# A change to a kernel

A Trainium2 kernel in raw Bass. Each change is traced through the code before it is run; then its result is given, and at the end why.

## The inputs

From the reference program:

~~~python
D_MODEL = 1024
BATCH = 1
SEQ = 1024
DEPTH = 1
POOL_WIDTH = D_MODEL // 2
POOL_GROUPS = 4
POOL_GROUP_DIM = POOL_WIDTH // POOL_GROUPS
POOL_WINDOWS = (2, 4, 8, 16)
N_HEADS = 8
HEAD_DIM = 64
ATTN_WIDTH = N_HEADS * HEAD_DIM
KV_DIM = HEAD_DIM
IDX_HEADS = 8
IDX_DIM = 64
TOPK_MAX = 256
ROPE_THETA = 500000.0
ROT_DIM = HEAD_DIM // 4
Q_BLOCK = 128
EPS = 1e-6
IN_SIZES = (
    POOL_WIDTH,
    POOL_WIDTH,
    ATTN_WIDTH,
    KV_DIM,
    KV_DIM,
    ATTN_WIDTH,
    IDX_HEADS * IDX_DIM,
    IDX_DIM,
    IDX_HEADS,
    D_MODEL,
    D_MODEL,
)
IN_WIDTH = 2 * POOL_WIDTH + 2 * ATTN_WIDTH + 2 * KV_DIM + IDX_HEADS * IDX_DIM + IDX_DIM + IDX_HEADS + 2 * D_MODEL
kernel_name = "hybrid_pool_dsa_gated_block"
_drawn_inputs = setup_inputs
def setup_inputs(seed: int = 0) -> dict:
    key = jax.random.key(seed)
    ks = jax.random.split(key, 16)
    f32 = jnp.float32
    x = jax.random.normal(ks[0], (BATCH, SEQ, D_MODEL), f32)
    c = jax.random.normal(ks[1], (BATCH, D_MODEL), f32)
    offsets = jax.random.randint(ks[2], (BATCH, 1), 0, 1024, dtype=jnp.int32)
    positions = offsets + jnp.arange(SEQ, dtype=jnp.int32)[None, :]
    w_ada = jax.random.normal(ks[3], (DEPTH, D_MODEL, 3 * D_MODEL), f32) * (0.5 * D_MODEL ** -0.5)
    b_ada = jax.random.normal(ks[4], (DEPTH, 3 * D_MODEL), f32) * 0.02
    norm_gain = 1.0 + 0.02 * jax.random.normal(ks[5], (DEPTH, D_MODEL), f32)
    w_in = jax.random.normal(ks[6], (DEPTH, D_MODEL, IN_WIDTH), f32) * D_MODEL ** -0.5
    w_pool_group = jax.random.normal(ks[7], (DEPTH, POOL_GROUPS, POOL_GROUP_DIM, POOL_GROUP_DIM), f32) * POOL_GROUP_DIM ** -0.5
    pool_scale = 1.0 + 0.02 * jax.random.normal(ks[8], (DEPTH, POOL_WIDTH), f32)
    q_norm_gain = 1.0 + 0.02 * jax.random.normal(ks[9], (DEPTH, HEAD_DIM), f32)
    k_norm_gain = 1.0 + 0.02 * jax.random.normal(ks[10], (DEPTH, HEAD_DIM), f32)
    w_branch_a = jax.random.normal(ks[11], (DEPTH, POOL_WIDTH, D_MODEL), f32) * POOL_WIDTH ** -0.5
    w_branch_b = jax.random.normal(ks[12], (DEPTH, ATTN_WIDTH, D_MODEL), f32) * ATTN_WIDTH ** -0.5
    w_out = jax.random.normal(ks[13], (DEPTH, D_MODEL, D_MODEL), f32) * D_MODEL ** -0.5
    return {"x": x, "c": c, "positions": positions, "w_ada": w_ada, "b_ada": b_ada,
            "norm_gain": norm_gain, "w_in": w_in, "w_pool_group": w_pool_group,
            "pool_scale": pool_scale, "q_norm_gain": q_norm_gain, "k_norm_gain": k_norm_gain,
            "w_branch_a": w_branch_a, "w_branch_b": w_branch_b, "w_out": w_out}
def setup_inputs(seed=0):
    import zlib
    import numpy as np
    out = dict(_drawn_inputs(seed))
    spreads = {}
    factors = {'b_ada': 6.435,
     'norm_gain': 8.0,
     'pool_scale': 8.0,
     'q_norm_gain': 8.0,
     'k_norm_gain': 8.0}
    for name, (base, spread) in spreads.items():
        noise = np.random.default_rng([zlib.crc32(name.encode()), seed]).standard_normal(out[name].shape)
        drawn = base * np.exp(spread * noise) if base else spread * noise
        out[name] = __import__('jax').numpy.asarray(drawn.astype(out[name].dtype))
    for name, factor in factors.items():
        out[name] = (out[name] * factor).astype(out[name].dtype)
    return out
~~~

## The kernel

This version passes the check below. Parts that the changes do not touch are left out, as marked.

~~~python
from contextlib import ExitStack
import numpy as np
import concourse.bass as bass
from concourse import mybir
F32, F32R, BF16, I32, U8 = (mybir.dt.float32, mybir.dt.float32r, mybir.dt.bfloat16, mybir.dt.int32, mybir.dt.uint8)
ACT, ALU, AX = mybir.ActivationFunctionType, mybir.AluOpType, mybir.AxisListType
P = 128
D = 1024
L = 1024
NT = L // P
KD = D // P
HALF = 512
H, HD = 8, 64
ROT = HD // 4
NF = ROT // 2
THETA = 500000.0
TOPK = min(256, L // 4)
FREE_BLOCKS = TOPK // P
NSEL = NT - FREE_BLOCKS
EPS = 1e-6
GROUPS = 4
KA = 512 // P
CW = 256
IDX_SCALE = float(H ** -0.5 * HD ** -0.5)
ATT_SCALE = float(HD ** -0.5)
MAGIC = 12582912.0
TWO_PI = (6.28125, 0.0019340515136718750, 1.2556416e-06)
# ... lines 28 to 31 left out
KR_KI, KR_WI, KR_K, KR_V, KR_W = 0, 64, 72, 136, 200
# ... lines 33 to 38 left out
def hybrid_layer(nc, x, c, positions, w_ada, b_ada, norm_gain, w_in, w_pool_group, pool_scale,
# ... lines 40 to 43 left out
    def cols(src, first, kt=KD):
# ... lines 45 to 65 left out
    for i in range(4):
        add(("wb", i), cols(w_branch_b, CW * i, KA))
# ... lines 68 to 73 stand in the diff
    for n, (ci, _) in enumerate(pieces):
# ... lines 75 to 90 left out
        Q_STEP[H * (b - 1) + 3], Q_STEP[H * (b - 1) + 5] = (b, 0), (b, 1)
# ... lines 92 to 101 stand in the diff
    for i in range(2):
        pp_uses += [("zb", i, t) for t in range(NT)]
# ... lines 104 to 114 left out
    PP_HT = len(pp_uses)
    pp_bank = [n % 2 for n in range(PP_HT)]
# ... lines 117 to 137 left out
    pp_at = {use: n for n, use in enumerate(pp_uses)}
    pp_prev, pp_done, pp_sig = [], [], []
    last_in, na, nv, full = {}, 0, 0, 0
    for n, use in enumerate(pp_uses):
# ... lines 142 to 144 left out
        by_dve = not by_act or use[0] == "yb"
# ... lines 146 to 151 stand in the diff
        name = [k for k, v in name_of.items() if v == ci][0]
# ... lines 153 to 178 left out
    pt_at, pt_done, na, nv = {}, [], 0, 0
    for n, (key, who) in enumerate(pt_uses):
        pt_at[key] = n
# ... lines 182 to 188 left out
    ps_at, ps_done, na, nv = {}, [], 0, 0
    for n, (key, who) in enumerate(ps_uses):
        ps_at[key] = n
        na += who == "a"
# ... lines 193 to 199 stand in the diff
        def sb(name, shape, dt=F32):
            return alloc(ctx, name, shape, dt)
        def sem(name):
            return ctx.enter_context(nc.semaphore(name))
        ident = sb("ident", [P, P])
        ident_b = sb("ident_b", [P, P], BF16)
        prefix = sb("prefix", [P, L], BF16)
        diag_bias = sb("diag_bias", [P, P], BF16)
        ident_r = sb("ident_r", [P, P], F32R)
        ones = sb("ones", [P, P])
        col = sb("col", [P, 28])
        pos_col = sb("pos_col", [P, NT])
        gains = sb("gains", [P, 2 * HD])
        c_col = sb("c_col", [P, KD])
        c_silu = sb("c_silu", [P, KD])
        shift = sb("shift", [P, 2 * KD])
        gmul = sb("gmul", [P, KD])
        rot_c = sb("rot_c", [P, NT, ROT])
        rot_s = sb("rot_s", [P, NT, ROT])
        ssx, rx, nx = sb("ssx", [P, NT]), sb("rx", [P, NT]), sb("nx", [P, NT])
        ssq, rq, nq = sb("ssq", [P, NT * H]), sb("rq", [P, NT * H]), sb("nq", [P, NT * H])
# ... lines 221 to 233 left out
        w_hi, w_lo = sb("w_hi", [P, 2, KD, CW], F32R), sb("w_lo", [P, 2, KD, CW], F32R)
        def zone(kib, *tenants):
# ... lines 236 to 239 left out
            sb(f"zone_{kib}".replace(".", "_"), [P, int(kib * 256)])
# ... lines 241 to 247 stand in the diff
                q_stk=alloc(s, "q_stk", [P, H, 2 * HD], F32R), qT=alloc(s, "qT", [P, 2, H, P], F32R),
                prob=alloc(s, "prob", [P, 3, L]),
# ... lines 250 to 257 left out
        (h_raw, wg_raw, col_rows, pos_i, pos_f, gain_row, angle, turns, reduced, trig), score, (y_row, prob_3) = zone(
            16.5, tenants_start,
# ... lines 260 to 266 stand in the diff
                kr = alloc(k, "kr", [P, NT, KR_W])
# ... lines 268 to 273 left out
            qi = alloc(s, "qi", [P, NSEL, H * HD])
# ... lines 275 to 312 left out
        (x_in, xT, ada_acc, kv_hi, kv_lo), ta, tc = zone(70.5, tenants_first, tenants_a, tenants_c)
        q_all, qi, kiT, qi_stk, qiT, kr, kst, rel, zb_out, q_sq = ta
# ... lines 315 to 319 left out
        pp = [ctx.enter_context(nc.psum_tensor(f"pp{i}", [P, 512], F32)) for i in range(2)]
        pt = [ctx.enter_context(nc.psum_tensor(f"pt{i}", [P, 512], F32)) for i in range(2)]
        ps = [ctx.enter_context(nc.psum_tensor(f"ps{i}", [P, 1024], F32)) for i in range(2)]
        q_dram = nc.dram_tensor("q_spill", [L, H * HD], F32).ap()
        zb_dram = nc.dram_tensor("zb_spill", [L, H * HD], F32).ap()
        sga_dram = nc.dram_tensor("sga_spill", [D, L], F32).ap()
        sgb_dram = nc.dram_tensor("sgb_spill", [D, L], F32).ap()
# ... lines 327 to 334 stand in the diff
        w_hi_done, w_lo_done = sem("w_hi_done"), sem("w_lo_done")
# ... lines 336 to 344 stand in the diff
        var_ready = sem("var_ready")
# ... lines 346 to 375 left out
        def wait_out(eng, n):
            if OUT_HOME[n] == "pt":
                eng.wait_ge(pt_full, pt_at[("out", n)] + 1)
                return pt[pt_at[("out", n)] % 2]
            if OUT_HOME[n] == "pp":
                eng.wait_ge(pp_full, pp_sig[pp_at[("out", n)]])
# ... lines 382 to 392 stand in the diff
            sp.dma_start(col_rows[0:8, :], norm_gain.rearrange("a (r p) -> (a r) p", p=P)).then_inc(cols_in, 16)
            sp.dma_start(col_rows[8:12, :], pool_scale.rearrange("a (r p) -> (a r) p", p=P)).then_inc(cols_in, 16)
            sp.dma_start(col_rows[12:28, :], b_ada[:, 0:2 * D].rearrange("a (r p) -> (a r) p", p=P)).then_inc(cols_in, 16)
            sp.dma_start(pos_i[:], positions.rearrange("a (r p) -> (a r) p", p=P)).then_inc(cols_in, 16)
            sp.dma_start(gain_row[:, 0:HD], q_norm_gain).then_inc(rows_in, 16)
            sp.dma_start(gain_row[:, HD:2 * HD], k_norm_gain).then_inc(rows_in, 16)
            ada = w_ada.rearrange("(p k) n -> p k n", k=KD)
            def load_piece(n):
                ci, p = pieces[n]
                if n >= RAW:
                    sp.wait_ge(w_lo_done, n - RAW + 1)
                for src, first, width, to in chunks[ci][1]:
                    view = src.rearrange("(k p) n -> p k n", p=P)
                    sp.dma_start(w_raw[:, n % RAW, :, to:to + width],
# ... lines 407 to 426 stand in the diff
                m, f = UNITS[u]
                r = (2 * i + m) * P
                if n >= 4:
                    sp.wait_ge(ma_out[n % 4], 16 * (n // 4))
# ... lines 431 to 450 left out
            def load_z(b):
                if b >= 2:
                    sp.wait_ge(y_done, 2 * (b - 1))
                sp.dma_start(z_row[:, b % 2, :], zb_dram[b * P:(b + 1) * P, :]).then_inc(z_in[b % 2], 16)
            def load_x_row(n):
                i, t = n // NT, n % NT
                if n >= 4:
# ... lines 458 to 464 stand in the diff
                load_sga(n)
            load_piece(nxt)
            sp.wait_ge(pp_full, PP_HT)
            sp.wait_ge(q_spilled, 16 * NT)
# ... lines 469 to 520 left out
        def split_home(n):
            ci, p = pieces[n]
            width = sum(w for _, _, w, _ in chunks[ci][1])
            if ci == name_of["kv"]:
                return kv_hi[:, 4 * p:4 * p + 4, :], kv_lo[:, 4 * p:4 * p + 4, :], w_raw[:, n % RAW, :, 0:width]
            return (w_hi[:, slot(ci), 4 * p:4 * p + 4, 0:width], w_lo[:, slot(ci), 4 * p:4 * p + 4, 0:width],
                    w_raw[:, n % RAW, :, 0:width])
        def split_piece_hi(act, n):
            hi, _, raw = split_home(n)
            act.wait_ge(raw_in[n % RAW], raw_ready[n])
            nc.scalar.activation(hi, raw, ACT.Copy).then_inc(w_hi_done, 1)
        def split_piece_lo(pool, n):
            hi, lo, raw = split_home(n)
            pool.wait_ge(w_hi_done, n + 1)
            nc.gpsimd.tensor_tensor(lo, raw, hi.bitcast(F32), ALU.subtract).then_inc(w_lo_done, 1)
# ... lines 536 to 551 left out
        MERGE_AFTER = {HEADS + 5: 0, HEADS + 6: 1}
# ... lines 553 to 559 stand in the diff
        @block.tensor
        def _(pe):
            def pp_claim(use):
                n = pp_at[use]
                if pp_prev[n] is not None:
                    wait_done(pe, pp_done[pp_prev[n]], pp_free_a, pp_free_v)
                return pp[pp_bank[n]]
# ... lines 567 to 571 left out
            def ps_claim(key):
                n = ps_at[key]
                if n >= 2:
                    wait_done(pe, ps_done[n - 2], ps_free_a, ps_free_v)
                return ps[n % 2]
            def product(o, a_hi, a_lo, b_hi, b_lo, first, last):
                nc.tensor.matmul(o, a_hi, b_hi, start=first, stop=False)
                nc.tensor.matmul(o, a_hi, b_lo, start=False, stop=False)
# ... lines 580 to 588 stand in the diff
                o = pp_claim(use)
                s, tok, ch = slot(ci), slice(f * HALF, (f + 1) * HALF), slice(m * P, (m + 1) * P)
# ... lines 591 to 593 left out
                last.then_inc(pp_full, 1)
            def yb_transposes(b):
                pe.wait_ge(y_done, 2 * b + 2)
                o = pt_claim(("yb", b)) if b >= YB_PT else pp_claim(("yb", b))
# ... lines 598 to 604 stand in the diff
            nc.tensor.transpose(o[:, 32:32 + NT], pos_f[:], ident[0:NT, 0:NT]).then_inc(pt_full, 1)
            pe.wait_ge(rows_in, 32)
            o = pt_claim("gains")
            nc.tensor.matmul(o[:, 0:2 * HD], ones[0:1, :], gain_row[:], start=True, stop=True).then_inc(pt_full, 1)
# ... lines 609 to 662 stand in the diff
                for k in range(KD):
                    if first and k % 4 == 0:
# ... lines 665 to 677 stand in the diff
# ... lines 678 to 707 left out
                rows_tile("qi", i, t)
# ... lines 709 to 890 left out
            for i in range(4):
                ci = name_of[("wo", i)]
                pe.wait_ge(w_lo_done, pieces_through[ci])
                for t in range(NT):
# ... lines 895 to 898 left out
                    tok = slice(t * P, (t + 1) * P)
# ... lines 900 to 904 left out
        def _(act):
            for t in range(NT // 2):
                act.dma_start(x_in[:, t, :], x[t * P:(t + 1) * P, :]).then_inc(x_tile_in[t], 16)
            act.wait_ge(consts, 1)
# ... lines 909 to 914 stand in the diff
            def square(t):
                act.wait_ge(x_tile_in[t], 16)
                junk_x = (h_raw if t >= NT // 2 else xT)[:, 0:2, :].rearrange("p a q -> p (a q)")
                nc.scalar.activation(junk_x, x_in[:, t, :], ACT.Square, accum_out=ssx[:, t:t + 1]).then_inc(ssx_done, 1)
                act.drain()
            def sqrt_half(f):
# ... lines 921 to 955 stand in the diff
            def pooled_round(g):
                act.wait_ge(ua_used, g + 1)
                nc.scalar.activation(yT_hi[:, g, :], win[:, 0, :], ACT.Copy).then_inc(pooled_hi, 1)
            def yb_hi(b):
                o = pt_take(("yb", b)) if b >= YB_PT else pp_take(("yb", b))
# ... lines 961 to 992 stand in the diff
            def q_tile(i, t):
                o = pp_take(("q", i, t))
                nc.scalar.activation(q_all[:, t, i * CW:(i + 1) * CW], o[:, 0:CW], ACT.Copy).then_inc(pp_free_a, 1)
# ... lines 996 to 1228 left out
        def _(pool):
# ... lines 1230 to 1243 left out
            gp.affine_select(out=diag_bias[:], in_=diag_bias[:], compare_op=ALU.is_ge, fill=NEG_BIAS, base=0,
                             pattern=[[-1, P]], channel_multiplier=1)
# ... lines 1246 to 1259 stand in the diff
            gp.tensor_tensor(wg_lo[:], wg_raw[:], wg_hi[:].bitcast(F32), ALU.subtract).then_inc(wg_lo_done, 1)
# ... lines 1261 to 1273 left out
            def ya_rest(n):
                g, f = n // 2, n % 2
                tok = slice(f * HALF, (f + 1) * HALF)
                pool.wait_ge(ya_hi, n + 1)
                nc.gpsimd.tensor_tensor(yT_lo[:, g, tok], z_silu[:, g % 2, tok], yT_hi[:, g, tok].bitcast(F32),
                                        ALU.subtract).then_inc(ya_lo, 1)
# ... lines 1280 to 1286 stand in the diff
                    qi_split_lo(FREE_BLOCKS)
# ... lines 1288 to 1294 left out
            def causal_scores(b):
                pool.wait_ge(block_scored, b - FREE_BLOCKS + 1)
                own = slice(score_at(b) + b * P, score_at(b) + (b + 1) * P)
# ... lines 1298 to 1430 left out
        def _(dve):
            v = nc.vector
            for k in range(31):
                v.memset(bit_i[:, k:k + 1], 1 << (30 - k))
# ... lines 1435 to 1552 stand in the diff
            v.tensor_copy(rot_c[:, :, NF:ROT], cos)
            v.tensor_scalar(rot_s[:, :, 0:NF], sin, -1.0, None, ALU.mult)
            v.tensor_copy(rot_s[:, :, NF:ROT], sin)
# ... lines 1556 to 1562 stand in the diff
            tmp_b = score[:, NT * ROT:2 * NT * ROT].rearrange("p (t r) -> p t r", r=ROT)
# ... lines 1564 to 1719 left out
                    dve.sem_inc(pt_free_v if OUT_HOME[n] == "pt" else pp_free_v, 1)
# ... lines 1721 to 1757 left out
                    v.tensor_tensor_reduce(prob[i % 4][:, 0:keys(b)], ps[ps_at[("S", i)] % 2][:, 0:keys(b)],
                                           bias[:, bias_at(b):bias_at(b + 1)], -ATT_SCALE, 3.0e38, ALU.add, ALU.min,
                                           neg_max[:, i % 4:i % 4 + 1]).then_inc(logit_done, 1)
# ... lines 1761 to 1803 left out
~~~

## The check

Each version is built for the chip and then run in the instruction-level simulator with its race detector on. The run must end, and the outputs must be finite and agree with the reference within bounds. A version can fail by a data race, a semaphore race, a deadlock, NaN or inf, wrong values, a read of memory that it has not written, or a refusal by the build. The simulator fills memory that was never written with NaN and refuses most reads of bytes that still belong to an earlier tile.

## Change 1, to the kernel above

~~~diff
--- before.py
+++ after.py
@@ -68,6 +68,7 @@
     for i in range(4):
         add(("wo", i), cols(w_out, CW * i))
     pieces = [(ci, p) for ci, (kt, _) in enumerate(chunks) for p in range(kt // 4)]
+    pieces[3], pieces[4] = pieces[4], pieces[3]
     pieces_through = [sum(k // 4 for k, _ in chunks[:ci + 1]) for ci in range(len(chunks))]
     RAW = 3
     raw_ready, got = [], [0] * RAW
@@ -92,10 +93,9 @@
     assert all(i >= max(H * b + 15, max(WA_STEP) + 1) for i, b in YB_STEP.items())
     assert len(YB_STEP) == NT and max(WA_STEP) < min(YB_STEP)
     pp_uses = []
-    EARLY = [(0, 2), (0, 3), (1, 2), (1, 3)]
+    EARLY = [2, 3]
     LATE = [(0, 4), (0, 5), (0, 6), (0, 7), (1, 4), (1, 5), (1, 6), (1, 7)]
-    pp_uses += [("kv", 0, 0), ("kv", 0, 1)] + [("qi", i, t) for i, t in EARLY]
-    pp_uses += [("kv", 0, 4), ("kv", 0, 5)] + [("qi", i, t) for i, t in LATE]
+    pp_uses += [("qi2", t) for t in EARLY] + [("qi", i, t) for i, t in LATE]
     Q_ORDER = [(0, 0), (0, 1), (1, 0), (1, 1)] + [(i, t) for t in range(2, NT) for i in range(2)]
     Q_FIRST = 4
     pp_uses += [("q", i, t) for i, t in Q_ORDER]
@@ -146,6 +146,8 @@
         na, nv, full = na + by_act, nv + by_dve, full + (use[0] != "pv")
         pp_done.append((na if by_act else 0, nv if by_dve else 0))
         pp_sig.append(full)
+    def qi_last(t):
+        return ("qi2", t) if t in EARLY else ("qi", 1, t)
     def slot(ci):
         return (ci - 1) % 2
     def chunk_done(ci):
@@ -193,7 +195,9 @@
         nv += who == "v"
         ps_done.append((na if who == "a" else 0, nv if who == "v" else 0))
     def ps_value(key):
-        return ps_at[key] + 1
+        return ps_at[key]
+    PAIRS = KD // 2
+    PE_ROWS = [[0, 1, 4, 5, 6], [0, 4, 5, 6], [4, 5], [4, 5]]
     with ExitStack() as ctx:
         def alloc(stack, name, shape, dt=F32):
             return stack.enter_context(nc.sbuf_tensor(name, shape, dt))
@@ -241,7 +245,7 @@
             return got
         ada_w, (hT_hi, hT_lo), att, (mT_hi, mT_lo) = zone(
             64,
-            lambda s: alloc(s, "ada_w", [P, KD, 2 * D]),
+            lambda s: (alloc(s, "ada_w0", [P, KD, L]), alloc(s, "ada_w1", [P, KD, L])),
             lambda s: (alloc(s, "hT_hi", [P, KD, L], F32R), alloc(s, "hT_lo", [P, KD, L], F32R)),
             lambda s: dict(
                 q_row=alloc(s, "q_row", [P, H * HD]), z_row=alloc(s, "z_row", [P, 2, H * HD]),
@@ -260,7 +264,7 @@
             lambda s: alloc(s, "score", [P, score_at(NT)]),
             lambda s: (alloc(s, "y_row", [P, Y_ROWS, H * HD]), alloc(s, "prob_3", [P, L])))
         def tenants_first(s):
-            return (alloc(s, "x_in", [P, NT, D]), alloc(s, "xT", [P, KD, HALF]), alloc(s, "ada_acc", [P, 2 * D]),
+            return (alloc(s, "x_in", [P, NT, D]), alloc(s, "xT", [P, KD, HALF]), alloc(s, "ada_acc", [P, 2, HALF]),
                     alloc(s, "kv_hi", [P, KD, KR_W], F32R), alloc(s, "kv_lo", [P, KD, KR_W], F32R))
         def tenants_a(s):
             with ExitStack() as k:
@@ -327,8 +331,7 @@
         ma_dram = nc.dram_tensor("ma_spill", [D, L], F32).ap()
         c_in, cols_in, rows_in, group_in = sem("c_in"), sem("cols_in"), sem("rows_in"), sem("group_in")
         x_tile_in = [sem(f"x_tile_in{t}") for t in range(NT)]
-        ada_in = [sem(f"ada_in{k}") for k in range(KD)]
-        ada_end = [sem(f"ada_end{i}") for i in range(4)]
+        ada_in = [[sem(f"ada_in{p}_{r}") for r in range(2)] for p in range(PAIRS)]
         raw_in = [sem(f"raw_in{i}") for i in range(RAW)]
         consts = sem("consts")
         dve_ready = sem("dve_ready")
@@ -336,9 +339,10 @@
         pp_full, pp_free_a, pp_free_v = sem("pp_full"), sem("pp_free_a"), sem("pp_free_v")
         pt_full, pt_free_a, pt_free_v = sem("pt_full"), sem("pt_free_a"), sem("pt_free_v")
         ps_full, ps_free_a, ps_free_v = sem("ps_full"), sem("ps_free_a"), sem("ps_free_v")
-        ada_sum = sem("ada_sum")
+        ada_sum, ada_used_p = sem("ada_sum"), sem("ada_used_p")
+        mod_full, mod_read, gmul_ready = sem("mod_full"), sem("mod_read"), sem("gmul_ready")
         c_silu_done, ssx_done, sqrt_done, trig_done = sem("c_silu_done"), sem("ssx_done"), sem("sqrt_done"), sem("trig_done")
-        xn_done, h_raw_done = sem("xn_done"), sem("h_raw_done")
+        xn_a, xn_v, h_raw_done = sem("xn_a"), sem("xn_v"), sem("h_raw_done")
         hT_hi_done, hT_lo_v, hT_lo_p = sem("hT_hi_done"), sem("hT_lo_v"), sem("hT_lo_p")
         wg_hi_done, wg_lo_done = sem("wg_hi_done"), sem("wg_lo_done")
         qi_roped, kst_ready = sem("qi_roped"), sem("kst_ready")
@@ -382,11 +386,10 @@
                 return pp[0]
             eng.wait_ge(out_full, n + 1)
             return ps[0][:, HALF:2 * HALF]
-        V_POS, V_COL, V_SIN = 1, 2, 3
-        V_MEAN, V_RSQRT = {0: 4, 1: 6}, {0: 5, 1: 7}
-        ADA_COLS = 2 * D // P
-        ADA_PE = 1
-        PARTS = ADA_PE + 1
+        V_POS, V_SIN = 1, 6
+        V_MEAN, V_RSQRT = {0: 2, 1: 4}, {0: 3, 1: 5}
+        def ada_rows(p):
+            return ada_w[p % 2][:, :, HALF:2 * HALF]
         @block.sync
         def _(sp):
             sp.dma_start(c_col[:], c.rearrange("a (p k) -> p (a k)", k=KD)).then_inc(c_in, 16)
@@ -407,20 +410,26 @@
                                  view[:, 4 * p:4 * p + 4, first:first + width]).then_inc(raw_in[n % RAW], 16)
             def load_x(t):
                 sp.dma_start(x_in[:, t, :], x[t * P:(t + 1) * P, :]).then_inc(x_tile_in[t], 16)
+            def load_ada(p):
+                if p >= 2:
+                    sp.wait_ge(ada_sum, p - 1)
+                    sp.wait_ge(ada_used_p, p - 1)
+                for r in range(2):
+                    for part in range(2):
+                        sp.dma_start(ada_rows(p)[:, 4 * r:4 * r + 4, part * CW:(part + 1) * CW],
+                                     ada[:, 4 * r:4 * r + 4, part * D + p * CW:part * D + (p + 1) * CW]).then_inc(ada_in[p][r], 16)
             load_piece(0)
             load_piece(1)
-            for k in range(KD - 1):
-                sp.dma_start(ada_w[:, k, :], ada[:, k, 0:2 * D]).then_inc(ada_in[k], 16)
-            for i in range(4):
-                ch = slice(i * HALF, (i + 1) * HALF)
-                sp.dma_start(ada_w[:, KD - 1, ch], ada[:, KD - 1, ch]).then_inc(ada_end[i], 16)
             load_piece(2)
-            load_x(4)
-            load_x(5)
+            load_ada(0)
             load_piece(3)
-            load_x(6)
-            load_x(7)
+            load_ada(1)
             load_piece(4)
+            load_ada(2)
+            load_piece(5)
+            load_ada(3)
+            for t in range(NT // 2, NT):
+                load_x(t)
             sp.dma_start(wg_raw[:], w_group.rearrange("g c d -> c g d")).then_inc(group_in, 16)
             def load_sga(n):
                 i, u = n // 4, n % 4
@@ -458,7 +467,7 @@
                     sp.wait_ge(o_row_done, n - 3)
                 sp.dma_start(x_row[:, n % 4, :], x[t * P:(t + 1) * P, i * CW:(i + 1) * CW]).then_inc(x_row_in[n % 4], 16)
             first_wa = pieces_through[name_of[("wa", 0)] - 1]
-            for n in range(5, first_wa + 4):
+            for n in range(6, first_wa + 4):
                 load_piece(n)
             nxt = first_wa + 4
             for n in range(3):
@@ -553,7 +562,6 @@
         assert sum(WB_AFTER.values()) == 3 * KA
         Q_STEPS = 2
         assert Q_STEPS * NSEL * H == (2 * NT - Q_FIRST) * KD
-        SPLIT_BY_V = 4
         NORM_IN = range(FREE_BLOCKS, FREE_BLOCKS + 4)
         NORM_TILE = {b: b - FREE_BLOCKS for b in NORM_IN}
         NORM_LATE = range(len(NORM_IN), NT)
@@ -580,9 +588,6 @@
                 return nc.tensor.matmul(o, a_lo, b_hi, start=False, stop=last)
             def rows_step(o, t, ci, k, width):
                 s, tok = slot(ci), slice(t * P, (t + 1) * P)
-                if ci == name_of["kv"]:
-                    return product(o[:, 0:KR_W], hT_hi[:, k, tok], hT_lo[:, k, tok], kv_hi[:, k, :], kv_lo[:, k, :],
-                                   k == 0, k == KD - 1)
                 return product(o[:, 0:width], hT_hi[:, k, tok], hT_lo[:, k, tok],
                                w_hi[:, s, k, 0:width], w_lo[:, s, k, 0:width], k == 0, k == KD - 1)
             def channels(use, ci, m, f, act_hi, act_lo, kt):
@@ -598,7 +603,11 @@
                 for j in range(4):
                     last = nc.tensor.transpose(o[:, j * P:(j + 1) * P], y_row[:, b % Y_ROWS, j * P:(j + 1) * P], ident[:])
                 last.then_inc(pt_full if b >= YB_PT else pp_full, 1)
+            def keep_warm(n):
+                for _ in range(n):
+                    nc.tensor.matmul(pp[1][:], ident_b[:], prefix[:, 0:512], start=True, stop=True)
             pe.wait_ge(consts, 1)
+            keep_warm(8)
             pe.wait_ge(dve_ready, V_POS)
             o = pt_claim("cols")
             nc.tensor.transpose(o[:, 0:28], col_rows[:], ident[0:28, 0:28])
@@ -609,54 +618,54 @@
             def h_transposes(n):
                 f, k = n // KD, n % KD
                 if k == 0:
-                    pe.wait_ge(xn_done, NT // 2 * (f + 1))
+                    pe.wait_ge(xn_a, NT // 4 * (f + 1))
+                    pe.wait_ge(xn_v, NT // 4 * (f + 1))
                 o = pt_claim(("h", n))
                 for j in range(4):
                     last = nc.tensor.transpose(o[:, j * P:(j + 1) * P], x_in[:, 4 * f + j, k * P:(k + 1) * P], ident[:])
                 last.then_inc(pt_full, 1)
             modulation = ps_claim("ada")
-            def keep_warm(n):
-                for _ in range(n):
-                    nc.tensor.matmul(pp[1][:], ident_b[:], prefix[:, 0:512], start=True, stop=True)
-            def ada_columns(k, first, end):
-                for j in range(first, end):
-                    nc.tensor.matmul(modulation[:, k * ADA_COLS + j:k * ADA_COLS + j + 1], ada_w[:, k, j * P:(j + 1) * P],
-                                     c_silu[:, k:k + 1], start=True, stop=True)
-            pe.wait_ge(c_silu_done, 1)
-            pe.wait_ge(ada_in[0], 16)
-            ada_columns(0, 0, ADA_COLS)
-            for n in range(KD):
-                h_transposes(n)
-            keep_warm(12)
-            for i in range(4):
-                pe.wait_ge(ada_sum, i + 1)
-                for j in range(4 * i, 4 * i + 4):
-                    last = nc.tensor.matmul(modulation[:, ADA_PE * ADA_COLS + j:ADA_PE * ADA_COLS + j + 1],
-                                            ada_acc[:, j * P:(j + 1) * P], ones[:, 0:1], start=True, stop=True)
-            last.then_inc(ps_full, 1)
-            keep_warm(4)
-            def kv_half(f):
-                ci = name_of["kv"]
-                o = [pp_claim(("kv", 0, 4 * f)), pp_claim(("kv", 0, 4 * f + 1))]
-                both = ps_claim(("kv2", f))
-                o += [both[:, 0:HALF], both[:, HALF:2 * HALF]]
-                for k in range(KD):
-                    if f == 0 and k % 4 == 0:
-                        pe.wait_ge(w_lo_done, k // 4 + 1)
-                    if f == 1 and k + 2 < KD:
-                        h_transposes(KD + k + 2)
-                    pe.wait_ge(hT_hi_done, KD * f + k + 1)
-                    if f == 0:
-                        pe.wait_ge(hT_lo_v, k + 1)
-                    elif k % 2 == 0:
-                        pe.wait_ge(hT_lo_v, KD + k // 2 + 1)
-                    else:
-                        pe.wait_ge(hT_lo_p, (k + 1) // 2)
+            def mod_column(p, j):
+                at = HALF * (p % 2) + j
+                return modulation[:, at:at + 1]
+            def ada_columns(p):
+                if p >= 2:
+                    pe.wait_ge(mod_read, p - 1)
+                for r in PE_ROWS[p]:
+                    pe.wait_ge(ada_in[p][r // 4], 32)
                     for j in range(4):
-                        last = rows_step(o[j], 4 * f + j, ci, k, KR_W)
-                        if k == KD - 1 and j < 2:
-                            last.then_inc(pp_full, 1)
-                last.then_inc(ps_full, 1)
+                        last = nc.tensor.matmul(mod_column(p, j), ada_rows(p)[:, r, j * P:(j + 1) * P], c_silu[:, r:r + 1],
+                                                start=(r == PE_ROWS[p][0] and j == 0), stop=False)
+                last.then_inc(ada_used_p, 1)
+            def ada_total(p):
+                pe.wait_ge(ada_sum, p + 1)
+                for j in range(4):
+                    last = nc.tensor.matmul(mod_column(p, j), ada_acc[:, p % 2, j * P:(j + 1) * P], ones[:, 0:1],
+                                            start=False, stop=(j == 3))
+                last.then_inc(mod_full, 1)
+            def kv_step(o, f, k):
+                pe.wait_ge(hT_hi_done, KD * f + k + 1)
+                if f == 0:
+                    pe.wait_ge(hT_lo_p, k + 1)
+                elif k % 2 == 0:
+                    pe.wait_ge(hT_lo_v, k // 2 + 1)
+                else:
+                    pe.wait_ge(hT_lo_p, KD + (k + 1) // 2)
+                for j in range(4):
+                    tok = slice((4 * f + j) * P, (4 * f + j + 1) * P)
+                    last = product(o[:, j * CW:j * CW + KR_W], hT_hi[:, k, tok], hT_lo[:, k, tok], kv_hi[:, k, :],
+                                   kv_lo[:, k, :], k == 0 and j % 2 == 0, k == KD - 1 and j % 2 == 1)
+                if k == KD - 1:
+                    last.then_inc(ps_full, 1)
+            def early_step(k):
+                pe.wait_ge(w_lo_done, 4 if k < 4 else 6)
+                for t in EARLY:
+                    o = pp_claim(("qi2", t)) if k == 0 else pp[pp_bank[pp_at[("qi2", t)]]]
+                    tok = slice(t * P, (t + 1) * P)
+                    last = product(o[:], hT_hi[:, k, tok], hT_lo[:, k, tok], w_hi[:, :, k, :], w_lo[:, :, k, :],
+                                   k == 0, k == KD - 1)
+                    if k == KD - 1:
+                        last.then_inc(pp_full, 1)
             def rows_tile(kind, i, t, first=False):
                 ci = name_of[(kind, i)]
                 o = pp_claim((kind, i, t))
@@ -665,13 +674,28 @@
                         pe.wait_ge(w_lo_done, pieces_through[ci - 1] + k // 4 + 1)
                     last = rows_step(o, t, ci, k, CW)
                 last.then_inc(pp_full, 1)
-            kv_half(0)
-            for i, t in EARLY:
-                rows_tile("qi", i, t, first=t == 2)
-                if (i, t) == (1, 2):
-                    h_transposes(KD)
-                    h_transposes(KD + 1)
-            kv_half(1)
+            pe.wait_ge(c_silu_done, 1)
+            ada_columns(0)
+            h_transposes(0)
+            h_transposes(1)
+            ada_total(0)
+            both = ps_claim(("kv2", 0))
+            for p in range(PAIRS):
+                pe.wait_ge(w_lo_done, 1 if p < PAIRS // 2 else 2)
+                kv_step(both, 0, 2 * p)
+                kv_step(both, 0, 2 * p + 1)
+                h_transposes(2 * p + 2)
+                h_transposes(2 * p + 3)
+                if p + 1 < PAIRS:
+                    ada_columns(p + 1)
+                    ada_total(p + 1)
+                early_step(2 * p)
+                early_step(2 * p + 1)
+            both = ps_claim(("kv2", 1))
+            for k in range(KD):
+                if k + 2 < KD:
+                    h_transposes(KD + k + 2)
+                kv_step(both, 1, k)
             def key_transposes(kind, s, f):
                 pe.wait_ge(kst_ready, 1 if kind == "ki" else 2)
                 o = pt_claim((kind, s, f))
@@ -909,6 +933,7 @@
             nc.scalar.activation(ident_r[:], ident[:], ACT.Copy)
             act.wait_ge(c_in, 16)
             nc.scalar.activation(c_silu[:], c_col[:], ACT.Silu).then_inc(c_silu_done, 1)
+            nc.scalar.activation(nq[:, 0:1], ones[:, 0:1], ACT.Sqrt)
             def pt_take(key):
                 act.wait_ge(pt_full, pt_at[key] + 1)
                 return pt[pt_at[key] % 2]
@@ -921,35 +946,37 @@
                 act.wait_ge(dve_ready, V_MEAN[f])
                 nc.scalar.activation(rx[:, 4 * f:4 * f + 4], ssx[:, 4 * f:4 * f + 4], ACT.Sqrt).then_inc(sqrt_done, 1)
             def scale(t):
-                nc.scalar.activation(x_in[:, t, :], x_in[:, t, :], ACT.Copy, scale=rx[:, t:t + 1]).then_inc(xn_done, 1)
+                nc.scalar.activation(x_in[:, t, :], x_in[:, t, :], ACT.Copy, scale=rx[:, t:t + 1]).then_inc(xn_a, 1)
             square(0)
             square(1)
+            sqrt_half(0)
             split_piece_hi(act, 0)
-            square(2)
             split_piece_hi(act, 1)
-            square(3)
-            act.wait_ge(dve_ready, V_SIN)
-            nc.scalar.activation(trig[:], reduced[:], ACT.Sin).then_inc(trig_done, 1)
-            sqrt_half(0)
             act.wait_ge(dve_ready, V_RSQRT[0])
-            for t in range(NT // 2):
-                scale(t)
-            for n in range(KD):
-                o = pt_take(("h", n))
-                nc.scalar.activation(xT[:, n, :], o[:], ACT.Copy).then_inc(pt_free_a, 1)
+            scale(0)
+            scale(1)
+            split_piece_hi(act, 2)
+            split_piece_hi(act, 3)
             def ht_hi(n):
                 f, k = n // KD, n % KD
-                act.wait_ge(h_raw_done, n + 1)
+                if f == 0:
+                    o = pt_take(("h", n))
+                    act.wait_ge(gmul_ready, k // 2 + 1)
+                    nc.scalar.activation(xT[:, k, :], o[:], ACT.Identity, scale=gmul[:, k:k + 1],
+                                         bias=shift[:, k:k + 1]).then_inc(pt_free_a, 1)
+                    act.wait_ge(pt_free_a, pt_done[pt_at[("h", n)]][0])
+                else:
+                    act.wait_ge(h_raw_done, k + 1)
                 nc.scalar.activation(hT_hi[:, k, f * HALF:(f + 1) * HALF], h_raw[:, n % 4, :] if f else xT[:, k, :],
                                      ACT.Copy).then_inc(hT_hi_done, 1)
-            SQUARE_AFTER = {1: 4, 2: 5, 4: 6, 6: 7}
-            for n in range(KD):
-                ht_hi(n)
-                if n in SQUARE_AFTER:
-                    square(SQUARE_AFTER[n])
-                if n == 5:
-                    split_piece_hi(act, 2)
-            split_piece_hi(act, 3)
+            for p in range(PAIRS):
+                ht_hi(2 * p)
+                ht_hi(2 * p + 1)
+                if p < 2:
+                    split_piece_hi(act, 4 + p)
+                if p == 2:
+                    square(4)
+                    square(5)
             def pp_take(use):
                 act.wait_ge(pp_full, pp_sig[pp_at[use]])
                 return pp[pp_bank[pp_at[use]]]
@@ -961,32 +988,27 @@
                 nc.scalar.activation(yT_hi[:, :, b * P:(b + 1) * P], o[:].rearrange("p (k q) -> p k q", q=P),
                                      ACT.Copy).then_inc(pt_free_a if b >= YB_PT else pp_free_a, 1)
             def kv_tiles(f):
-                for t in range(4 * f, 4 * f + 2):
-                    o = pp_take(("kv", 0, t))
-                    nc.scalar.activation(kr[:, t, :], o[:, 0:KR_W], ACT.Copy).then_inc(pp_free_a, 1)
                 act.wait_ge(ps_full, ps_value(("kv2", f)))
-                o = ps[ps_at[("kv2", f)] % 2][:].rearrange("p (t w) -> p t w", t=2)
-                nc.scalar.activation(kr[:, 4 * f + 2:4 * f + 4, :], o[:, :, 0:KR_W], ACT.Copy).then_inc(ps_free_a, 1)
+                o = ps[ps_at[("kv2", f)] % 2][:].rearrange("p (t w) -> p t w", w=CW)
+                nc.scalar.activation(kr[:, 4 * f:4 * f + 4, :], o[:, :, 0:KR_W], ACT.Copy).then_inc(ps_free_a, 1)
             def qi_tile(i, t):
                 o = pp_take(("qi", i, t))
                 nc.scalar.activation(qi[:, t - FREE_BLOCKS, i * CW:(i + 1) * CW], o[:, 0:CW],
                                      ACT.Copy).then_inc(pp_free_a, 1)
-            kv_tiles(0)
             sqrt_half(1)
-            split_piece_hi(act, 4)
-            split_piece_hi(act, 5)
-            qi_tile(0, 2)
             act.wait_ge(dve_ready, V_RSQRT[1])
             scale(4)
             scale(5)
-            qi_tile(0, 3)
-            scale(6)
-            scale(7)
-            qi_tile(1, 2)
+            kv_tiles(0)
             ht_hi(KD)
-            qi_tile(1, 3)
-            for n in range(KD + 1, 2 * KD):
+            ht_hi(KD + 1)
+            for t in EARLY:
+                o = pp_take(("qi2", t))
+                nc.scalar.activation(qi[:, t - FREE_BLOCKS, :], o[:], ACT.Copy).then_inc(pp_free_a, 1)
+            for n in range(KD + 2, 2 * KD):
                 ht_hi(n)
+            act.wait_ge(dve_ready, V_SIN)
+            nc.scalar.activation(trig[:], reduced[:], ACT.Sin).then_inc(trig_done, 1)
             act.wait_ge(group_in, 16)
             nc.scalar.activation(wg_hi[:], wg_raw[:], ACT.Copy).then_inc(wg_hi_done, 1)
             kv_tiles(1)
@@ -1246,14 +1268,19 @@
             pool.drain()
             gp.memset(rope_a[:], 0.0).then_inc(consts, 1)
             def ht_lo(n):
-                k = n - KD
+                f, k = n // KD, n % KD
                 pool.wait_ge(hT_hi_done, n + 1)
-                tok = slice(HALF, 2 * HALF)
-                gp.tensor_tensor(hT_lo[:, k, tok], h_raw[:, n % 4, :], hT_hi[:, k, tok].bitcast(F32),
+                tok = slice(f * HALF, (f + 1) * HALF)
+                gp.tensor_tensor(hT_lo[:, k, tok], h_raw[:, n % 4, :] if f else xT[:, k, :], hT_hi[:, k, tok].bitcast(F32),
                                  ALU.subtract).then_inc(hT_lo_p, 1)
-            pool.wait_ge(dve_ready, V_RSQRT[1])
-            for n in range(SPLIT_BY_V, 6):
+            for n in range(3):
                 split_piece_lo(pool, n)
+            for p in range(PAIRS):
+                ht_lo(2 * p)
+                ht_lo(2 * p + 1)
+                if p < 2:
+                    pool.wait_ge(w_lo_done, 4 + p)
+                    split_piece_lo(pool, 4 + p)
             for n in range(KD + 1, 2 * KD, 2):
                 ht_lo(n)
             pool.wait_ge(wg_hi_done, 1)
@@ -1280,7 +1307,7 @@
             pool.wait_ge(trig_done, 2)
             for n in range(NSEL):
                 t = n + FREE_BLOCKS
-                pool.wait_ge(pp_free_a, pp_at[("qi", 1, t)] + 1)
+                pool.wait_ge(pp_free_a, pp_at[qi_last(t)] + 1)
                 rope(qi[:, n, :].rearrange("p (h d) -> p h d", d=HD), t).then_inc(qi_roped, 1)
                 pool.wait_ge(qi_roped, n + 1)
                 if n == 1:
@@ -1435,118 +1462,138 @@
                 v.memset(bit_f[:, k:k + 1], float(1 << (30 - k)))
             v.memset(bit_i[:, 31:32], 0)
             v.memset(bit_f[:, 31:32], 0.0)
+            def square(t):
+                dve.wait_ge(x_tile_in[t], 16)
+                v.tensor_tensor_reduce(ada_acc[:].rearrange("p a q -> p (a q)"), x_in[:, t, :], x_in[:, t, :], 1.0, 0.0,
+                                       ALU.mult, ALU.add, ssx[:, t:t + 1])
+                dve.drain()
+            def mean_half(f):
+                ts = slice(4 * f, 4 * f + 4)
+                dve.wait_ge(ssx_done, NT // 4 * (f + 1))
+                v.tensor_scalar(ssx[:, ts], ssx[:, ts], 1.0 / D, EPS, ALU.mult, ALU.add).then_inc(dve_ready, 1)
+            def rsqrt_step(y, mean, tmp):
+                v.reciprocal(y, y)
+                dve.drain()
+                v.tensor_tensor(tmp, y, y, ALU.mult)
+                dve.drain()
+                v.tensor_tensor(tmp, tmp, mean, ALU.mult)
+                dve.drain()
+                v.tensor_scalar(tmp, tmp, -0.5, 1.5, ALU.mult, ALU.add)
+                dve.drain()
+                v.tensor_tensor(y, y, tmp, ALU.mult)
+                dve.drain()
+            def rsqrt_half(f):
+                ts = slice(4 * f, 4 * f + 4)
+                dve.wait_ge(sqrt_done, 2 if f else 1)
+                rsqrt_step(rx[:, ts], ssx[:, ts], nx[:, ts])
+                v.tensor_copy(nx[:, ts], rx[:, ts]).then_inc(dve_ready, 1)
+            def scale(t):
+                v.tensor_scalar(x_in[:, t, :], x_in[:, t, :], rx[:, t:t + 1], None, ALU.mult).then_inc(xn_v, 1)
+            def split_piece_v(n):
+                hi, lo, raw = split_home(n)
+                dve.wait_ge(w_hi_done, n + 1)
+                dve.wait_ge(w_lo_done, n)
+                v.tensor_tensor(lo, raw, hi.bitcast(F32), ALU.subtract).then_inc(w_lo_done, 1)
+            def ada_fold(p):
+                acc, rows = ada_acc[:, p % 2, :], ada_rows(p)
+                own = [r for r in range(KD) if r not in PE_ROWS[p]]
+                for r in own:
+                    dve.wait_ge(ada_in[p][r // 4], 32)
+                    if r == own[0]:
+                        ins = v.tensor_scalar(acc, rows[:, r, :], c_silu[:, r:r + 1], None, ALU.mult)
+                    else:
+                        ins = v.scalar_tensor_tensor(acc, rows[:, r, :], c_silu[:, r:r + 1], acc, ALU.mult, ALU.add)
+                    if r != own[-1]:
+                        dve.drain()
+                ins.then_inc(ada_sum, 1)
+            def ada_finish(p):
+                dve.wait_ge(mod_full, p + 1)
+                at, ks = HALF * (p % 2), slice(2 * p, 2 * p + 2)
+                ins = v.tensor_tensor(shift[:].rearrange("p (s k) -> p s k", s=2)[:, :, ks],
+                                      ps[0][:, at:at + 4].rearrange("p (s k) -> p s k", s=2),
+                                      col[:, 12:28].rearrange("p (s k) -> p s k", s=2)[:, :, ks], ALU.add)
+                ins.then_inc(mod_read, 1)
+                dve.drain()
+                v.tensor_tensor(gmul[:, ks], shift[:, KD + 2 * p:KD + 2 * p + 2], col[:, ks], ALU.mult).then_inc(gmul_ready, 1)
+            square(2)
+            square(3)
             dve.wait_ge(cols_in, 64)
             v.tensor_copy(pos_f[:], pos_i[:]).then_inc(dve_ready, 1)
+            mean_half(0)
             dve.wait_ge(pt_full, pt_at["cols"] + 1)
             v.tensor_copy(col[:], pt[0][:, 0:28])
             v.tensor_copy(pos_col[:], pt[0][:, 32:32 + NT]).then_inc(pt_free_v, 1)
             dve.wait_ge(pt_full, pt_at["gains"] + 1)
             v.tensor_copy(gains[:], pt[1][:, 0:2 * HD]).then_inc(pt_free_v, 1)
-            dve.drain()
-            v.tensor_scalar(nx[:], pos_col[:], 0.0, None, ALU.add).then_inc(dve_ready, 1)
-            for k in range(NF):
-                v.tensor_scalar(angle[:, :, k], pos_col[:], float(np.float32(THETA ** (-2.0 * k / ROT))), None, ALU.mult)
-            dve.drain()
-            ang = angle[:].rearrange("p t f -> p (t f)")
-            v.tensor_scalar(turns[:, 0, :], ang, float(1 / (2 * np.pi)), MAGIC, ALU.mult, ALU.add)
-            v.tensor_scalar(turns[:, 1, :], ang, float(1 / (2 * np.pi)), 0.25, ALU.mult, ALU.add)
-            dve.drain()
-            v.tensor_scalar(turns[:, 1, :], turns[:, 1, :], MAGIC, None, ALU.add)
-            dve.drain()
-            v.tensor_scalar(turns[:], turns[:], MAGIC, None, ALU.subtract)
-            dve.drain()
-            for s in range(2):
-                v.scalar_tensor_tensor(reduced[:, s, :], turns[:, s, :], -TWO_PI[0], ang, ALU.mult, ALU.add)
-            for part in TWO_PI[1:]:
-                dve.drain()
-                v.scalar_tensor_tensor(reduced[:], turns[:], -part, reduced[:], ALU.mult, ALU.add)
-            dve.drain()
-            v.tensor_scalar(reduced[:, 1, :], reduced[:, 1, :], float(np.pi / 2), None, ALU.add)
-            dve.drain()
-            v.tensor_scalar(reduced[:], reduced[:], 3.1415925, -3.1415925, ALU.min, ALU.max).then_inc(dve_ready, 1)
-            def rsqrt_step(y, mean, tmp):
-                v.reciprocal(y, y)
-                dve.drain()
-                v.tensor_tensor(tmp, y, y, ALU.mult)
-                dve.drain()
-                v.tensor_tensor(tmp, tmp, mean, ALU.mult)
-                dve.drain()
-                v.tensor_scalar(tmp, tmp, -0.5, 1.5, ALU.mult, ALU.add)
-                dve.drain()
-                v.tensor_tensor(y, y, tmp, ALU.mult)
-                dve.drain()
-            def ada_product(k, cols=slice(0, 2 * D)):
-                c = c_silu[:, k:k + 1]
-                if k == ADA_PE:
-                    return v.tensor_scalar(ada_acc[:, cols], ada_w[:, k, cols], c, None, ALU.mult)
-                dve.drain()
-                return v.scalar_tensor_tensor(ada_acc[:, cols], ada_w[:, k, cols], c, ada_acc[:, cols], ALU.mult, ALU.add)
+            rsqrt_half(0)
+            scale(2)
+            scale(3)
+            v.tensor_scalar(col[:, 12 + KD:28], col[:, 12 + KD:28], 1.0, None, ALU.add)
             dve.wait_ge(c_silu_done, 1)
-            def mean_half(f):
-                ts = slice(4 * f, 4 * f + 4)
-                dve.wait_ge(ssx_done, NT if f else NT // 2)
-                v.tensor_scalar(ssx[:, ts], ssx[:, ts], 1.0 / D, EPS, ALU.mult, ALU.add).then_inc(dve_ready, 1)
-            def rsqrt_half(f):
-                ts = slice(4 * f, 4 * f + 4)
-                dve.wait_ge(sqrt_done, 2 if f else 1)
-                rsqrt_step(rx[:, ts], ssx[:, ts], nx[:, ts])
-                v.tensor_copy(nx[:, ts], rx[:, ts]).then_inc(dve_ready, 1)
-            def split_piece_v(n):
-                hi, lo, raw = split_home(n)
-                dve.wait_ge(w_hi_done, n + 1)
-                v.tensor_tensor(lo, raw, hi.bitcast(F32), ALU.subtract).then_inc(w_lo_done, 1)
-            split_piece_v(0)
-            split_piece_v(1)
-            mean_half(0)
-            rsqrt_half(0)
-            for k in range(ADA_PE, KD - 1):
-                dve.wait_ge(ada_in[k], 16)
-                ada_product(k)
-            v.tensor_scalar(col[:, 12 + KD:28], col[:, 12 + KD:28], 1.0, None, ALU.add)
-            for i in range(4):
-                dve.wait_ge(ada_end[i], 16)
-                ada_product(KD - 1, slice(i * HALF, (i + 1) * HALF)).then_inc(ada_sum, 1)
-            dve.wait_ge(ps_full, 1)
-            v.tensor_reduce(shift[:], ps[0][:, 0:PARTS * ADA_COLS].rearrange("p (i j) -> p j i", i=PARTS), AX.X,
-                            ALU.add).then_inc(ps_free_v, 1)
-            dve.drain()
-            v.tensor_tensor(shift[:], shift[:], col[:, 12:28], ALU.add)
-            dve.drain()
-            v.tensor_tensor(gmul[:], shift[:, KD:2 * KD], col[:, 0:KD], ALU.mult)
-            dve.drain()
-            def ht_lo(j):
-                f, k = j // KD, j % KD
-                tok = slice(f * HALF, (f + 1) * HALF)
-                dve.wait_ge(hT_hi_done, j + 1)
-                v.tensor_tensor(hT_lo[:, k, tok], h_raw[:, j % 4, :] if f else xT[:, k, :], hT_hi[:, k, tok].bitcast(F32),
-                                ALU.subtract).then_inc(hT_lo_v, 1)
-            for k in range(KD + 1):
-                if k < KD:
-                    if k == 0:
-                        dve.wait_ge(pt_free_a, pt_done[pt_at[("h", KD - 1)]][0])
-                    v.tensor_scalar(xT[:, k, :], xT[:, k, :], gmul[:, k:k + 1], shift[:, k:k + 1],
-                                    ALU.mult, ALU.add).then_inc(h_raw_done, 1)
-                if k:
-                    ht_lo(k - 1)
-                if k == KD - 1:
-                    split_piece_v(2)
+            ada_fold(0)
+            ada_finish(0)
             split_piece_v(3)
+            for p in range(1, PAIRS):
+                ada_fold(p)
+                ada_finish(p)
+            dve.wait_ge(mod_read, PAIRS)
+            dve.sem_inc(ps_free_v, 1)
+            square(6)
+            square(7)
             mean_half(1)
             rsqrt_half(1)
-            for n in range(KD, 2 * KD):
-                k = n % KD
+            scale(6)
+            scale(7)
+            def trig_angles():
+                for k in range(NF):
+                    v.tensor_scalar(angle[:, :, k], pos_col[:], float(np.float32(THETA ** (-2.0 * k / ROT))), None, ALU.mult)
+                dve.drain()
+            ang = angle[:].rearrange("p t f -> p (t f)")
+            def trig_turns():
+                v.tensor_scalar(turns[:, 0, :], ang, float(1 / (2 * np.pi)), MAGIC, ALU.mult, ALU.add)
+                v.tensor_scalar(turns[:, 1, :], ang, float(1 / (2 * np.pi)), 0.25, ALU.mult, ALU.add)
+                dve.drain()
+                v.tensor_scalar(turns[:, 1, :], turns[:, 1, :], MAGIC, None, ALU.add)
+                dve.drain()
+                v.tensor_scalar(turns[:], turns[:], MAGIC, None, ALU.subtract)
+                dve.drain()
+            def trig_reduce():
+                for s in range(2):
+                    v.scalar_tensor_tensor(reduced[:, s, :], turns[:, s, :], -TWO_PI[0], ang, ALU.mult, ALU.add)
+                for part in TWO_PI[1:]:
+                    dve.drain()
+                    v.scalar_tensor_tensor(reduced[:], turns[:], -part, reduced[:], ALU.mult, ALU.add)
+                dve.drain()
+            def trig_clip():
+                v.tensor_scalar(reduced[:, 1, :], reduced[:, 1, :], float(np.pi / 2), None, ALU.add)
+                dve.drain()
+                v.tensor_scalar(reduced[:], reduced[:], 3.1415925, -3.1415925, ALU.min, ALU.max).then_inc(dve_ready, 1)
+            def ht_lo(k):
+                tok = slice(HALF, 2 * HALF)
+                dve.wait_ge(hT_hi_done, KD + k + 1)
+                v.tensor_tensor(hT_lo[:, k, tok], h_raw[:, k % 4, :], hT_hi[:, k, tok].bitcast(F32),
+                                ALU.subtract).then_inc(hT_lo_v, 1)
+            trig_angles()
+            for k in range(KD):
+                n = KD + k
                 dve.wait_ge(pt_full, pt_at[("h", n)] + 1)
-                if n >= KD + 4:
-                    if n % 2 == 0:
-                        dve.wait_ge(hT_lo_v, KD + (n - KD - 4) // 2 + 1)
+                if k >= 4:
+                    if k % 2 == 0:
+                        dve.wait_ge(hT_lo_v, (k - 4) // 2 + 1)
                     else:
-                        dve.wait_ge(hT_lo_p, (n - KD - 5) // 2 + 1)
-                v.tensor_scalar(h_raw[:, n % 4, :], pt[pt_at[("h", n)] % 2][:], gmul[:, k:k + 1], shift[:, k:k + 1],
+                        dve.wait_ge(hT_lo_p, KD + (k - 5) // 2 + 1)
+                v.tensor_scalar(h_raw[:, k % 4, :], pt[pt_at[("h", n)] % 2][:], gmul[:, k:k + 1], shift[:, k:k + 1],
                                 ALU.mult, ALU.add).then_inc(h_raw_done, 1)
-                dve.wait_ge(h_raw_done, n + 1)
+                dve.wait_ge(h_raw_done, k + 1)
                 dve.sem_inc(pt_free_v, 1)
-                if n % 2 == 0:
-                    ht_lo(n)
+                if k % 2 == 0:
+                    ht_lo(k)
+                if k == 1:
+                    trig_turns()
+                if k == 3:
+                    trig_reduce()
+                if k == 5:
+                    trig_clip()
             dve.wait_ge(trig_done, 1)
             sin, cos = (trig[:, s, :].rearrange("p (t f) -> p t f", f=NF) for s in range(2))
             v.tensor_copy(rot_c[:, :, 0:NF], cos)
@@ -1556,7 +1603,6 @@
             dve.drain()
             v.tensor_copy(nq[:, 0:1], rx[:, 0:1]).then_inc(trig_done, 1)
             dve.wait_ge(wg_lo_done, 1)
-            dve.wait_ge(pp_free_a, pp_at[("kv", 0, 5)] + 1)
             dve.wait_ge(ps_free_a, ps_done[ps_at[("kv2", 1)]][0])
             ki, kk, vv = kr[:, :, KR_KI:KR_KI + HD], kr[:, :, KR_K:KR_K + HD], kr[:, :, KR_V:KR_V + HD]
             tmp_a = score[:, 0:NT * ROT].rearrange("p (t r) -> p t r", r=ROT)
~~~

### Trace

1. Hunks in order.
- `pieces[3]`/`pieces[4]` swapped: load and split order.
- `EARLY` becomes tiles 2, 3 with uses `("qi2", t)`; kv leaves `pp_uses`.
- `qi_last` added; `ps_value` loses its `+ 1`; `PAIRS`, `PE_ROWS` added.
- `ada_w` becomes two 32 KiB buffers; `ada_acc` halves to 4 KiB, so `kv_hi`/`kv_lo` move down 4 KiB.
- Semaphores: `ada_in[p][r]`, `ada_used_p`, `mod_full`, `mod_read`, `gmul_ready`, `xn_a`, `xn_v`.
- `V_*` renumbered; SP loads reordered.
- PE: warm-up moved first; modulation, kv and early steps interleaved over four pairs.
- ACT, Pool and DVE: squares, scales, splits, affine and trig redistributed.
- Pool's rope wait and DVE's kv wait adjusted.

2. Pieces. kv is 0, 1; then qi0 p0 (2), qi1 p0 (3), qi0 p1 (4), qi1 p1 (5). `early_step` waits `w_lo_done` 4 for k<4, which covers both first halves, and 6 afterwards. kv waits 1, then 2. Slots `(ci - 1) % 2` are 0 and 1, matching `w_hi[:, :, k, :]`, 2x256 = 512 columns, one bank. `raw_ready` is built from `pieces` after the swap. The 3-D moving operand against 2-D `o[:]` has 512 elements on both sides.

3. Is `w_lo_done`, raised by Pool and DVE, a semaphore race? Pool raises it to 3; DVE's `split_piece_v(3)` waits `w_lo_done, n` = 3 before raising 4; Pool waits `4 + p` before pieces 4 and 5. Each switch of writer is ordered. `load_piece(3)` waits 1, (4) waits 2, (5) waits 3, so raw slots are free.

4. Ada loads. Each `ada_in[p][r]` receives two DMAs, total 32, and both readers wait 32, the full count that the Trainium skill's "DMA: Bandwidth & Descriptors" requires. `load_ada(2)` reuses buffer 0 after `ada_sum` 1 and `ada_used_p` 1: DVE and PE have both finished p=0. p=3 uses 2 and 2. Columns: 0..255 shift for k=2p, 2p+1, 256..511 scale, so `mod_column` j = (s, k) matches `ada_finish`'s rearrangement. Rows for p=0: PE 0,1,4,5,6, DVE 2,3,7; p=1: PE 0,4,5,6, DVE 1,2,3,7; p=2, 3: PE 4,5, DVE the other six. None is missing.

5. Does hT overwrite live ada data? `ada_rows` uses the upper half only; f=0 writes the lower. The first f=1 write needs `h_raw_done` 1, which DVE issues after `ada_finish(3)` and hence `mod_full` 4. All ada reads are over by then.

6. Modulation PSUM. p%2 picks the bank within `ps[0]`. Start is set only for the first row with j=0. By "PSUM — Partial Sum Buffer" that clears the bank's bits, j=1..3 overwrite, and later rows add. `ada_total` adds with start False. p=2 waits `mod_read` 1 and p=3 waits 2, so PE never writes a bank DVE reads. kv: j=0 and j=2 start banks 0 and 1 of a `ps` tensor; j=1 and j=3 find clear bits and overwrite. Both sums are right.

7. `ada_acc`. Slot p%2: fold(2) rewrites slot 0 after `mod_full` 1, waited in finish(0). `square(6)` overwrites both slots after `mod_full` 4. Squares 2, 3 end in drains before fold(0). Multiply-adds have `dve.drain()` between them. The fused square takes (scale 1.0, initial 0.0, mult, add), the argument order of the existing logits call.

8. Norm chain. `dve_ready`: pos 1, mean0 2, rsqrt0 3, mean1 4, rsqrt1 5, clip 6; this equals the `V_` constants. `ssx_done` comes from ACT only: 2, then 4. `rx` is drained before the `nx` copy signals it. Tiles 0, 1, 4, 5 go to ACT and 2, 3, 6, 7 to DVE; transposes wait 2 and 2, then 4 and 4.

9. f=0 affine. ACT reads `gmul`, `shift` after `gmul_ready` k//2+1; `shift` is drained before that increment. The self-wait on `pt_free_a` makes `xT` visible before the hi copy. Pool reads `xT` after `hT_hi_done`. `square(4)`/`square(5)` junk goes to `h_raw`; DVE's first `h_raw` write comes after `ssx_done` 4, closing that overlap.

10. f=1. `h_raw_done` is k+1 for writer and reader. Reuse at k=4 needs `hT_lo_v` 1, at k=5 `hT_lo_p` 9, at k=7 10: the values for k=0, 1, 3. PE's `KD + (k + 1)//2` is 9 at k=1 and 12 at k=7; Pool supplies 8+4.

11. Deadlock? Start: PE columns(0), h0, h1, then `ada_total(0)` needs DVE fold(0), which needs only loads and `c_silu`. Finish(0) opens ACT ht_hi(0), (1), then Pool lo, then `kv_step` 0, 1. h2 needs h0's bank, freed. Columns(1) need `load_ada(1)`, behind `load_piece(3)`, which needs `w_lo_done` 1 from Pool's first split. DVE's `split_piece_v(3)` precedes fold(1) and needs ACT split 3, issued before ht_hi. Middle: early k=4 needs `w_lo_done` 6; Pool does piece 5 after ht_lo(3), ACT after ht_hi(3). End: h8 needs `xn_a` 4; ACT reaches `scale(4)` after ht_hi(7) and mean1, which needs x 4..7, queued behind `load_ada(3)` that needs counts of 2 only. `trig` waits for clip at k=5; DVE's k=6, 7 need ACT ht_hi, issued before Sin. No cycle.

12. PSUM counts. `ada` no longer raises `ps_full`, so kv2 0 is 1 = `ps_at`. The kv2 1 claim of `ps[0]` waits `ps_free_v` 1, raised after `mod_read` 4. DVE's kv wait is `ps_done` of kv2 1. `pp` parity is kept: 16 uses became 10. `qi_last(2)` gives index 0, wait 1. The lines classifying `"qi2"` as an ACT use, `chunk_done`'s body and other `("qi", 1, t)` lookups are left out.

13. Warm-up now precedes other PE work. `prefix` and `ident_b` must be filled by `consts` 1; Pool's shown increment follows `pool.drain()`, and the writers' lines are left out. `pp[1]` is next written by PE itself with start.

14. Does the 4 KiB move put `kv_hi` (now at 52 KiB) under `kr` or `qi`? Offsets in `tenants_a` are partly left out. `kr`'s first half and `qi` tiles 2, 3 were already written while kv was live; `qi`'s early part is exactly 4 KiB, which would fit the remaining `ada_acc` space if it sat there. This stays open. x_in 0..3 and `xT` are finished by kv step 7. The dummy `nq[:, 0:1]` Sqrt is rewritten much later, after ordered waits.

15. No printed line yields a fault. The riskiest access is the shared ada/hT storage, closed by `dve.wait_ge(mod_full, p + 1)` ahead of every f=1 `h_raw_done`. The remaining risk is in unseen bookkeeping for `"qi2"` and the zone offsets. The forecast is a pass.

Verdict before the run: it passes the check (chance of passing: 77 in 100).

### Result

The version passed the check. It also gave the right result on a Trainium2 chip.

## Why change 1 passed

A near version failed with a data race:

~~~text
RaceCondition: Single-core race (core 0)
READ(c_silu) without proper synchronization with prior op WRITE(c_silu) which is Activation instruction #6, but this READ is only synchronized with Activation instructions through #0.
Prior Instruction I-6297 : ACT Activation wait:S[c_in]>=16 out=[dt.float32@c_silu_set:[[8, 128], [1, 8]]] in=[dt.float32@c_col_set:[[8, 128], [1, 8]], 0, 1, 0] func=ActivationFunctionType.Silu  update:S[c_silu_done]++1
[cut]
~~~

From that version to this one:

~~~diff
--- before.py
+++ after.py
@@ -196,5 +196,5 @@
         ps_done.append((na if who == "a" else 0, nv if who == "v" else 0))
     def ps_value(key):
-        return ps_at[key] + 1
+        return ps_at[key]
     PAIRS = KD // 2
     PE_ROWS = [[0, 1, 4, 5, 6], [0, 4, 5, 6], [4, 5], [4, 5]]
@@ -655,5 +655,5 @@
                     tok = slice((4 * f + j) * P, (4 * f + j + 1) * P)
                     last = product(o[:, j * CW:j * CW + KR_W], hT_hi[:, k, tok], hT_lo[:, k, tok], kv_hi[:, k, :],
-                                   kv_lo[:, k, :], k == 0 and j % 2 == 0, k == KD - 1)
+                                   kv_lo[:, k, :], k == 0 and j % 2 == 0, k == KD - 1 and j % 2 == 1)
                 if k == KD - 1:
                     last.then_inc(ps_full, 1)
@@ -675,4 +675,5 @@
                     last = rows_step(o, t, ci, k, CW)
                 last.then_inc(pp_full, 1)
+            pe.wait_ge(c_silu_done, 1)
             ada_columns(0)
             h_transposes(0)
~~~

PE reads `c_silu[:, r:r + 1]` as the moving operand in `ada_columns`; ACT writes it with the Silu activation, which signals `c_silu_done`. The change moves the modulation matmuls into new helpers, so the wait that stood before the old `ada_columns(0, 0, ADA_COLS)` has to be carried along. It is: `pe.wait_ge(c_silu_done, 1)` precedes the new `ada_columns(0)`, and later calls follow it in PE program order.

Nothing earlier on PE orders that read. `ada_in[0][r]` covers the DMA of the weights, not ACT's write of `c_silu`. `dve_ready` at `V_POS` is raised before DVE itself waits for `c_silu_done`.

The near version lacked exactly this wait. Its message names WRITE(c_silu) as Activation instruction #6, I-6297, with the reader synchronized only through #0. The reading instruction is cut; it is likely PE's first `ada_columns(0)` matmul, since DVE keeps its own `dve.wait_ge(c_silu_done, 1)` before `ada_fold(0)`.

The deciding rule is that a read on another engine needs a wait that covers the writer's completion, on the writer's own signal or on a later one that follows from it. The message enforces it, and the Trainium skill's "Trainium Architecture — The Big Picture" states that engines run in parallel and synchronize only through semaphores.

The near version's other two differences, in `ps_value` and the stop flag, are not what the message reports; their effect alone is not run.

The trace in hindsight. The pass was reached by sound checks of storage, banks and counts, chiefly steps 4 to 12, but the access that broke in the near version was not closed. Step 4 gave both ada readers their wait of 32 on the weights and never asked who orders `c_silu` for PE. Step 11 mentions `c_silu` only as a need of DVE's fold(0), and step 15 names the shared ada/hT storage as the riskiest access instead.

Steps 12, 13 and 14 rested partly on left-out lines: the ACT classification of `"qi2"`, the writers of `prefix` and `ident_b`, and the `tenants_a` offsets. The result settles these doubts for the check, and the chip run gave right values.

To carry over. When a change rebuilds matmuls on an engine into new helpers, list every operand and find that engine's own wait that covers each writer; here the wait on `ada_in[0]` for the DMA-loaded weights does not cover the small vector that another engine computes.
